# A change to a kernel

A Trainium2 kernel in Tile. Each change is traced through the code before it is run; then its result is given, and at the end why.

## The inputs

From the reference program:

~~~python
D_MODEL = 2048
BATCH = 1
SEQ = 512
DEPTH = 1
CHUNK = 64
MEM_TOKENS = 256
NORM_EPS = 1e-6
GDN_HEAD_DIM = 128
GDN_WIDTH = D_MODEL // 2
GDN_HEADS = GDN_WIDTH // GDN_HEAD_DIM
GDN_CONV = 4
GDN_COLS = 4 * GDN_WIDTH + 2 * GDN_HEADS
RWKV_HEAD_DIM = 64
RWKV_WIDTH = D_MODEL - GDN_WIDTH
RWKV_HEADS = RWKV_WIDTH // RWKV_HEAD_DIM
RWKV_DECAY_RANK = 64
RWKV_AAA_RANK = 64
RWKV_GATE_RANK = 160
RWKV_GN_EPS = 64e-5
RWKV_COLS = 3 * RWKV_WIDTH + RWKV_DECAY_RANK + RWKV_AAA_RANK + RWKV_GATE_RANK
IN_PROJ_COLS = GDN_COLS + RWKV_COLS
XA_HEADS = 4
XA_HEAD_DIM = D_MODEL // XA_HEADS
D_FF = 4 * D_MODEL
kernel_name = "hybrid_gdn_rwkv7_xattn_block"
~~~

The reference program's inputs, by name, type and shape:

~~~text
x: float32 [1, 512, 2048]
mem: float32 [1, 256, 2048]
norm_mix: float32 [1, 2048]
w_in: float32 [1, 2048, 7472]
gdn_conv_w: float32 [1, 4, 3072]
gdn_A_log: float32 [1, 8]
gdn_dt_bias: float32 [1, 8]
gdn_norm_w: float32 [1, 128]
rwkv_mu: float32 [1, 3360]
rwkv_w0: float32 [1, 1024]
rwkv_w2: float32 [1, 64, 1024]
rwkv_a0: float32 [1, 1024]
rwkv_a2: float32 [1, 64, 1024]
rwkv_g2: float32 [1, 160, 1024]
rwkv_k_k: float32 [1, 1024]
rwkv_k_a: float32 [1, 1024]
rwkv_r_k: float32 [1, 16, 64]
rwkv_ln_w: float32 [1, 1024]
rwkv_ln_b: float32 [1, 1024]
w_out: float32 [1, 2048, 2048]
norm_xattn: float32 [1, 2048]
norm_mem: float32 [1, 2048]
xattn_wq: float32 [1, 2048, 2048]
xattn_wk: float32 [1, 2048, 2048]
xattn_wv: float32 [1, 2048, 2048]
xattn_wo: float32 [1, 2048, 2048]
norm_mlp: float32 [1, 2048]
mlp_w_up: float32 [1, 2048, 8192]
mlp_w_down: float32 [1, 8192, 2048]
norm_final: float32 [2048]
~~~

## The kernel

This version passes the check below. Parts that the changes do not touch are left out, as marked.

~~~python
import math
from contextlib import ExitStack
import numpy as np
import concourse.bass as bass
import concourse.tile as tile
from concourse import mybir
F32 = mybir.dt.float32
F32R = mybir.dt.float32r
AF = mybir.ActivationFunctionType
ALU = mybir.AluOpType
AX = mybir.AxisListType
PSUM = bass.MemoryType.PSUM
DRAM = bass.MemoryType.DRAM
P = 128
T = 512
M = 256
KD = 16
GH = 8
NIN = 59
C = math.exp(-0.5)
CST = {}
_off = 0
for _n, _w in (("ident", 128), ("ones", 128), ("bones", 128), ("mA", 128),
               ("lv64", 2 * 64), ("lv128", 3 * 128), ("sneg", 128), ("mbias", 128),
# ... lines 25 to 30 left out
for _n, _w in (("norm_mix", 16), ("norm_xattn", 16), ("norm_mem", 16), ("norm_mlp", 16),
# ... lines 32 to 37 left out
def constants():
# ... lines 39 to 43 left out
    put("ident", np.eye(P))
    put("ones", 1.0)
# ... lines 46 to 54 left out
    put("lv64", np.concatenate([np.tile(level(64, 16 << l), (2, 1)) for l in range(2)], 1))
    put("lv128", np.concatenate([level(128, 16 << l) for l in range(3)], 1))
# ... lines 57 to 60 left out
def build(tc, I, out):
    nc = tc.nc
    V, S, GP, PE = nc.vector, nc.scalar, nc.gpsimd, nc.tensor
    es = ExitStack()
    pc = es.enter_context(tc.tile_pool(name="pc", bufs=1))
    pd = es.enter_context(tc.tile_pool(name="pd", bufs=1, space=DRAM))
    ps = es.enter_context(tc.tile_pool(name="ps", bufs=1, space=PSUM))
    pw = es.enter_context(tc.tile_pool(name="pw", bufs=1))
    pa = es.enter_context(tc.tile_pool(name="pa", bufs=1))
    pq_cm = tc.tile_pool(name="pq", bufs=1)
    pq = pq_cm.__enter__()
    prm = pc.tile([P, NPRM], F32, name="prm")
    nc.sync.dma_start(prm, I["prm"])
    NC0 = 256
    cst0 = pc.tile([P, NC0], F32, name="cst0")
    nc.sync.dma_start(cst0, I["cst"][:, 0:NC0])
    cst = pq.tile([P, NCST - NC0], F32, name="cst")
    nc.sync.dma_start(cst, I["cst"][:, NC0:])
    def K(name):
        o, w = CST[name]
        return cst0[:, o:o + w] if o < NC0 else cst[:, o - NC0:o - NC0 + w]
    def col(name, i=0):
        o, w = PRM[name]
        return prm[:, o + i:o + i + 1]
    def cols(name):
        o, w = PRM[name]
        return prm[:, o:o + w]
    ident, ones, bones = K("ident"), K("ones"), K("bones")
    def cbias(v, nm):
        t = pc.tile([P, 1], F32, name=f"cb_{nm}")
        V.memset(t, float(v))
        return t
    b_eps6 = cbias(1e-6, "e6")
# ... lines 94 to 101 stand in the diff
        S.activation(o, x, AF.Ln, bias=eps, scale=scale)
        if bias is None:
            S.activation(o, o, AF.Exp, scale=-0.5)
        else:
            S.activation(o, o, AF.Exp, scale=-0.5, bias=bias)
    def split(src, hi, lo, gain=None):
        if gain is None:
            S.copy(hi, src)
            V.tensor_tensor(out=lo, in0=src, in1=hi.bitcast(F32), op=ALU.subtract)
        else:
            S.activation(hi, src, AF.Copy, scale=gain)
            V.scalar_tensor_tensor(out=lo, in0=src, scalar=gain, in1=hi.bitcast(F32),
                                   op0=ALU.mult, op1=ALU.subtract)
    NWR, NWS, NY = 3, 2, 6
    wcnt = [0]
    def wload(src):
        wcnt[0] += 1
        raw = pw.tile([P, 1024], F32, tag="wraw", name=f"wraw{wcnt[0]}", bufs=NWR)
        nc.sync.dma_start(raw if len(src.shape) == 2 else raw.rearrange("p (a b) -> p a b", b=P), src)
        hi = pw.tile([P, 1024], F32R, tag="whi", name=f"whi{wcnt[0]}", bufs=NWS)
# ... lines 122 to 136 stand in the diff
    KQd = [pd.tile([P, 1024], F32, name=f"kqd{i}", tag=f"kqd{i}") for i in range(16)]
    VOd = [pd.tile([P, 8, 512], F32, name=f"vod{i}", tag=f"vod{i}") for i in range(4)]
    rstd = pc.tile([P, T], F32, name="rstd")
    pm_cm = tc.tile_pool(name="pm", bufs=1)
    pm = pm_cm.__enter__()
    cnt = [0]
    def tl(tag, w=512, bufs=1, dt=F32, pool=None):
        cnt[0] += 1
        return (pool or pm).tile([P, w], dt, tag=tag, name=f"{tag}_{cnt[0]}", bufs=bufs)
# ... lines 146 to 151 stand in the diff
    for k in range(KD):
        if k == 8:
            pre.append(wload(I["w_in"][0][:, 1024:2048]))
        xr = tl(("gq", "gk", "gv", "gz")[k % 4])
        nc.sync.dma_start(xr, I["xT"][:, k, :])
        hi, lo = act_tile(f"xhi{k}"), act_tile(f"xlo{k}")
        split(xr, hi, lo, col("norm_mix", k))
        xhi.append(hi)
        xlo.append(lo)
        if k == 0:
            S.activation(acc, xr, AF.Square)
        else:
# ... lines 164 to 172 stand in the diff
    hw0, ha0, hka = dp[:, 27:35], dp[:, 35:43], dp[:, 43:51]
    for o, n in ((hw0, "w0"), (ha0, "a0"), (hka, "ka")):
        V.tensor_scalar(out=o, in0=cols(n), scalar1=0.5, scalar2=None, op0=ALU.mult)
    hgnw = dp[:, 148:149]
    V.tensor_scalar(out=hgnw, in0=col("gnw"), scalar1=0.5, scalar2=None, op0=ALU.mult)
    hconv = dp[:, 51:147]
    V.tensor_scalar(out=hconv, in0=cols("conv"), scalar1=0.5, scalar2=None, op0=ALU.mult)
    nA = dp[:, 147:148]
# ... lines 181 to 200 stand in the diff
    shiftmix(0, 0, wa)
    S.activation(wa[0:64, :], wa[0:64, :], AF.Tanh)
    shiftmix(1, 1, sg1)
    S.activation(sg1, sg1, AF.Tanh, scale=0.5)
    V.tensor_scalar(out=sg1, in0=sg1, scalar1=0.5, scalar2=0.5, op0=ALU.mult, op1=ALU.add)
    shiftmix(2, 2, y2)
    S.activation(y2[0:32, :], y2[0:32, :], AF.Tanh, scale=0.5)
    V.tensor_scalar(out=y2[0:32, :], in0=y2[0:32, :], scalar1=0.5, scalar2=0.5,
                    op0=ALU.mult, op1=ALU.add)
    R = tl("gE")
    V.memset(R, 0.0)
    g8 = slice(32, 40)
    b8 = slice(64, 72)
    x_, e_ = short(), short()
    V.tensor_scalar(out=x_[g8, :], in0=y2[g8, :], scalar1=col("dtb")[g8, :], scalar2=None, op0=ALU.add)
    V.scalar_tensor_tensor(out=e_[g8, :], in0=x_[g8, :], scalar=-1.0, in1=x_[g8, :],
                           op0=ALU.mult, op1=ALU.min)
    S.activation(e_[g8, :], e_[g8, :], AF.Exp)
    S.activation(e_[g8, :], e_[g8, :], AF.Ln, bias=b_one[g8, :])
    V.scalar_tensor_tensor(out=x_[g8, :], in0=x_[g8, :], scalar=0.0, in1=e_[g8, :],
                           op0=ALU.max, op1=ALU.add)
    V.tensor_scalar(out=x_[g8, :], in0=x_[g8, :], scalar1=nA[g8, :], scalar2=None, op0=ALU.mult)
    rs128 = tl("E2")
    V.memset(rs128[g8, :], 1.0)
    for c in range(4):
        V.memset(rs128[g8, c * P:c * P + 1], 0.0)
    V.tensor_tensor_scan(out=R[g8, :], data0=rs128[g8, :], data1=x_[g8, :], initial=0.0,
                         op0=ALU.mult, op1=ALU.add)
    R3 = R.rearrange("p (c t) -> p c t", t=P)
    tail = tl("kp")
    t3 = tail.rearrange("p (c t) -> p c t", t=P)
    V.tensor_tensor(out=t3[g8], in0=R3[g8, :, P - 1:P].broadcast_to([8, 4, P]),
                    in1=R3[g8], op=ALU.subtract)
    S.activation(R[96:104, :], tail[g8, :], AF.Exp)
    S.activation(R[b8, :], y2[b8, :], AF.Tanh, scale=0.5)
    V.tensor_scalar(out=R[b8, :], in0=R[b8, :], scalar1=0.5, scalar2=0.5, op0=ALU.mult, op1=ALU.add)
# ... lines 237 to 243 stand in the diff
    hA, hB = slice(0, 64), slice(64, 128)
    WTz = pq.tile([P, 8, P], F32, name="WTz")
# ... lines 246 to 267 stand in the diff
    bg = {}
    def views(z, n):
        full = z.rearrange("(g s) -> g s", s=n * n + n)[:, 0:n * n].rearrange("g (r c) -> r g c", c=n)
        blk = z.rearrange("(q u) -> q u", u=16 * n + 16)[:, 0:16 * n].rearrange(
            "q (r c) -> q r c", c=n)[:, :, 0:16]
        return full, blk
    for n in (64, 128):
        for t in ("T", "U"):
            size = NB[n] * (n * n + n)
            z = pd.tile([size], F32, name=f"bg{n}{t}", tag=f"bg{n}{t}")
            zr = z.rearrange("(r c) -> r c", r=130 if n == 64 else 129)
            for r0 in range(0, zr.shape[0], P):
# ... lines 280 to 286 stand in the diff
        nd = pd.tile([NB[n] * (n * n + n)], F32, name=f"nd{nm}", tag=f"nd{nm}")
        full, blk = views(nd, n)
        store(full)
        s1, s2 = short(512, sh), short(512, sh)
        q = lambda a: a[0:np_].rearrange("p (a b) -> p a b", b=16)
        D, Td, Ud = q(s1[:, 0:256]), q(s1[:, 256:512]), q(s2[:, 0:256])
        nc.scalar.dma_start(D, blk)
        GP.memset(s1[0:np_, 256:512], 0.0)
        GP.memset(s1[0:np_, 256:512:17], 1.0)
        for j in range(15):
            m = 15 - j
            t = s2[0:np_, 256:256 + m * (j + 1)].rearrange("p (a b) -> p a b", b=j + 1)
            GP.tensor_tensor(out=t, in0=D[:, j, j + 1:16].unsqueeze(2).broadcast_to([np_, m, j + 1]),
# ... lines 300 to 306 stand in the diff
            full, blk = views(z, n)
            nc.scalar.dma_start(blk, b)
            if half:
                nc.scalar.dma_start(v(dst)[hA], full[:, 0:8, :])
# ... lines 311 to 316 stand in the diff
            mk = masks[:, l * n:(l + 1) * n].unsqueeze(1).broadcast_to([P, nb, n])
            X = tl(tags[0])
            px = psb(f"{nm}x{l}", mx)
# ... lines 320 to 325 stand in the diff
                p1 = psb(f"{nm}t{l}", mx)
                for c in range(nb):
                    for r in rows:
                        mm(v(p1)[r, c, :], v(Tt)[r, c, :], v(X)[r, c, :])
# ... lines 330 to 351 stand in the diff
        tw = short()
        S.activation(tw, pW, AF.Tanh, scale=0.5, bias=hw0[:, j:j + 1])
        V.tensor_scalar(out=tw, in0=tw, scalar1=-0.5 * C, scalar2=-0.5 * C, op0=ALU.mult, op1=ALU.add)
        Lg = short()
        V.tensor_tensor_scan(out=Lg, data0=K("rst64"), data1=tw, initial=0.0, op0=ALU.mult, op1=ALU.add)
        E1 = pm.tile([P, 8, 65], F32, tag="E1", name=f"E1_{j}", bufs=1)
        V.memset(E1[:, :, 0:1], 1.0)
        S.activation(E1[:, :, 1:65], c3(Lg), AF.Exp)
        E2 = tl("E2")
# ... lines 361 to 376 stand in the diff
        kE = short()
        V.scalar_tensor_tensor(out=kE, in0=kk, scalar=0.5, in1=E2, op0=ALU.mult, op1=ALU.mult)
        AR = pm.tile([P, 8, 2, 64], F32, tag="AR", name=f"AR{j}", bufs=1)
        V.tensor_tensor(out=AR[:, :, 1, :], in0=c3(r_), in1=E1[:, :, 1:65], op=ALU.mult)
        V.scalar_tensor_tensor(out=AR[:, :, 0, :], in0=c3(kk), scalar=-1.0, in1=E1[:, :, 0:64],
                               op0=ALU.mult, op1=ALU.mult)
        for h, a, b in ((hA, 0, 1), (hB, 1, 0)):
            V.scalar_tensor_tensor(out=BK[h, :, a, :], in0=c3(tA)[h], scalar=1.0, in1=c3(kE)[h],
                                   op0=ALU.add, op1=ALU.mult)
            V.tensor_tensor(out=BK[h, :, b, :], in0=c3(kp)[h], in1=c3(E2)[h], op=ALU.mult)
        rk = short()
# ... lines 388 to 393 stand in the diff
        V.tensor_tensor(out=bon, in0=pb, in1=v_, op=ALU.mult)
        flat = lambda a: a.rearrange("p a b -> p (a b)")
        G = []
        for h, nm in ((hA, "A"), (hB, "B")):
            g = pm.tile([P, 8, P], F32, tag=f"G{nm}", name=f"G{nm}{j}", bufs=1)
            for q in range(2):
                pg = psb(f"pg{nm}{j}_{q}")
                for c in range(4):
                    mm(pg[:, c * P:(c + 1) * P], flat(BK[h, q * 4 + c]), flat(AR[h, q * 4 + c]))
                V.tensor_tensor(out=g[:, q * 4:q * 4 + 4, :], in0=pg.rearrange("p (c t) -> p c t", t=P),
                                in1=K("mA").unsqueeze(1).broadcast_to([P, 4, P]), op=ALU.mult)
            G.append(g)
        GA, GB = G
# ... lines 407 to 422 stand in the diff
        for c in range(8):
            for a, b in cross:
                mm(pv[b, CS[c]], v_[a, CS[c]], ident[a, a])
        UV = pm.tile([P, 2, 512], F32, tag="BK", name=f"UV{j}", bufs=1)
        U, VV = UV[:, 0], UV[:, 1]
        S.copy(VV, pv)
        for c in range(8):
            for a, b in heads:
# ... lines 431 to 436 stand in the diff
                mm(pak[b, CS[c]], (GA if a == hB else GB)[a, c, 0:64], VV[a, CS[c]])
        AkV = tl("tA")
        S.copy(AkV, pak)
        for c in range(7):
            for a, b in cross:
                mm(pkv[b, CS[c]], Kt[a, CS[c]], VV[a, CS[c]])
        Qs = tl("Qs")
        V.tensor_tensor(out=c3(Qs)[:, 1:8], in0=c3(pkv)[:, 0:7],
                        in1=lam[:, 0:7].unsqueeze(2).broadcast_to([P, 7, 64]), op=ALU.mult)
        pov = psb(f"pov{j}")
        for c in range(8):
            for a, b in cross:
# ... lines 449 to 455 stand in the diff
                mm(pu[b, CS[c]], Tt[a, c, :], AkV[a, CS[c]])
        V.tensor_copy(U, pu)
        for c in range(1, 8):
            for a, b in heads:
# ... lines 460 to 470 stand in the diff
            if c > 0:
                V.scalar_tensor_tensor(out=Qs[:, nx], in0=Qs[:, CS[c]], scalar=lm, in1=Qs[:, nx],
# ... lines 473 to 481 stand in the diff
                mm(po[b, CS[c]], U[a, CS[c]], (GA if b == hA else GB)[a, c, 64:128], start=c == 7, stop=False)
        for c in range(1, 8):
            for a, b in heads:
# ... lines 485 to 502 stand in the diff
        V.tensor_tensor(out=cen, in0=pg, in1=cen, op=ALU.mult)
        nc.scalar.dma_start(mixd[8 + j], cen)
# ... lines 505 to 512 stand in the diff
            S.activation(a, y[:, 0:512], AF.Copy, scale=cv(0))
            for i in range(1, 4):
                V.scalar_tensor_tensor(out=a, in0=y[:, i:i + 512], scalar=cv(i), in1=a,
                                       op0=ALU.mult, op1=ALU.add)
            t = gsh()
            S.activation(t, a, AF.Tanh)
            o = tl(("gq", "gk", "gv")[s])
# ... lines 520 to 525 stand in the diff
        zs = tl("gz")
        V.scalar_tensor_tensor(out=zs, in0=zt, scalar=1.0, in1=z, op0=ALU.add, op1=ALU.mult)
        c3 = lambda a: a.rearrange("p (c t) -> p c t", t=P)
        nrm = []
# ... lines 530 to 535 stand in the diff
            rsq(rn, pn, 1.0, b_eps6, bias)
            xn = tl(("gkn", "gqn")[len(nrm)])
# ... lines 538 to 546 stand in the diff
        V.tensor_copy(eg.unsqueeze(2), c3(EG)[:, :, P - 1:P])
        for c in range(4):
            cs = slice(c * P, (c + 1) * P)
            V.scalar_tensor_tensor(out=E[:, cs], in0=E[:, cs], scalar=RT[:, c, 0, h:h + 1],
                                   in1=K("mbias"), op0=ALU.subtract, op1=ALU.min)
        S.activation(E, E, AF.Exp)
        Es = tl("gEs")
        GP.tensor_tensor(out=c3(Es), in0=c3(E), in1=K("sneg").unsqueeze(1).broadcast_to([P, 4, P]), op=ALU.mult)
        kb = tl("gk")
        V.tensor_tensor(out=kb, in0=kn, in1=B, op=ALU.mult)
# ... lines 557 to 562 stand in the diff
            mm(pkk[:, cs], kn[:, cs], kb[:, cs])
        for c in range(4):
            cs = slice(c * P, (c + 1) * P)
            mm(pqk[:, cs], kn[:, cs], qn[:, cs])
# ... lines 567 to 585 stand in the diff
            r1 = vb[:, cs]
            if c > 0:
                p1 = psb(f"gs1_{h}_{c}", "scg", 1)
# ... lines 589 to 597 stand in the diff
            mm(p3[:, 0:P], kt[:, cs], vns[:, cs])
            nx = slice((c + 1) * P, (c + 2) * P)
            if c == 0:
                S.copy(Ss[:, nx], p3[:, 0:P])
# ... lines 602 to 607 stand in the diff
            mm(po[:, cs], vns[:, cs], Aq[:, cs], start=True, stop=c == 0)
            if c > 0:
                mm(po[:, cs], Ss[:, cs], qd[:, cs], start=False, stop=True)
        o = gsh()
# ... lines 612 to 617 stand in the diff
        rsq(rs, pn, 1.0 / 128, b_eps6)
        V.tensor_tensor(out=o, in0=o, in1=rs, op=ALU.mult)
# ... lines 620 to 630 stand in the diff
    def btile(nm):
        return pl.tile([P, 512], F32R, tag="actb", name=nm, bufs=32)
    def sl2(w=512):
# ... lines 634 to 670 stand in the diff
            wh, wl = wload(I["wqT"][n][:, g * 1024:(g + 1) * 1024])
            pt = psb(f"kq{n}_{g}", "mm", 2)
            for hh in range(2):
                o = pt[:, hh * M:(hh + 1) * M]
                for d in range(4):
                    k = g * 8 + hh * 4 + d
                    sl = slice((hh * 4 + d) * P, (hh * 4 + d + 1) * P)
                    mm(o, wh[:, sl], khi[k], start=(d == 0), stop=False)
                    mm(o, wh[:, sl], klo[k], start=False, stop=False)
                    mm(o, wl[:, sl], khi[k], start=False, stop=(d == 3))
            ev = sl2()
            S.copy(ev, pt)
            nc.scalar.dma_start(KQd[n][:, g * 512:(g + 1) * 512], ev)
        r = sl2()
        nc.sync.dma_start(r, mixd[n])
        hi, lo = btile(f"oh{n}"), btile(f"ol{n}")
# ... lines 687 to 693 stand in the diff
            for q in range(2):
                wh, wl = wload(I["wo"][g, h][:, q * 1024:(q + 1) * 1024])
                for mt in range(2):
                    for e in range(2):
                        d = q * 2 + e
                        sl = slice(e * 512, e * 512 + 512)
                        vh = vhi[h * 4 + d][:, mt * P:(mt + 1) * P]
                        vl = vlo[h * 4 + d][:, mt * P:(mt + 1) * P]
                        mm(pts[mt], vh, wh[:, sl], start=(d == 0), stop=False)
                        mm(pts[mt], vh, wl[:, sl], start=False, stop=False)
                        mm(pts[mt], vl, wh[:, sl], start=False, stop=(d == 3))
            for mt in range(2):
                ev = sl2()
                S.copy(ev, pts[mt])
                nc.scalar.dma_start(VOd[g][:, h * 2 + mt, :], ev)
    def finish(n, acc):
        if n == 0:
            S.activation(acc, hres[n], AF.Square)
        else:
            sq = sl2()
            S.activation(sq, hres[n], AF.Square)
            V.tensor_tensor(out=acc, in0=acc, in1=sq, op=ALU.add)
    acc = pl.tile([P, T], F32, tag="acc", name="acc1", bufs=1)
    hh_, hl_ = [], []
    for n in range(KD):
        xr = sl2()
        nc.sync.dma_start(xr, I["xT"][:, n, :])
        pt = psb(f"op{n}", "mm", 2)
        gemm(pt, I["w_out"][n], KD, oh, ol)
        V.tensor_tensor(out=hres[n], in0=pt, in1=xr, op=ALU.add)
        hi, lo = act_tile(f"hh{n}"), act_tile(f"hl{n}")
        split(hres[n], hi, lo, col("norm_xattn", n))
        hh_.append(hi)
        hl_.append(lo)
        finish(n, acc)
    pcol = psb("pcol")
    for t in range(4):
        mm(pcol[:, t:t + 1], acc[:, t * P:(t + 1) * P], ones[:, 0:1])
    rcol = pc.tile([P, 4], F32, name="rcol")
    rsq(rcol, pcol[:, 0:4], 1.0 / 2048, b_eps6)
    V.tensor_scalar(out=rcol, in0=rcol, scalar1=512.0 ** -0.5, scalar2=None, op0=ALU.mult)
    nrcol = pc.tile([P, 4], F32, name="nrcol")
    V.tensor_scalar(out=nrcol, in0=rcol, scalar1=-1.0, scalar2=None, op0=ALU.mult)
    phi = [btile(f"phi{m}") for m in range(8)]
    plo = [btile(f"plo{m}") for m in range(8)]
    for g in range(2):
        pts = [psb(f"sc{g}_{t}", ("mm", "mm", "mg", "mg")[t]) for t in range(4)]
        for n2 in range(8):
            cnt[0] += 1
            raw = pw.tile([P, 1024], F32, tag="wraw", name=f"kqr{cnt[0]}", bufs=NWR)
            for i in range(2):
                nc.sync.dma_start(raw[:, i * 512:(i + 1) * 512], KQd[2 * n2 + i][:, g * 512:(g + 1) * 512])
            wh = pw.tile([P, 1024], F32R, tag="whi", name=f"kqh{cnt[0]}", bufs=NWS)
            wl = pw.tile([P, 1024], F32R, tag="wlo", name=f"kql{cnt[0]}", bufs=NWS)
            split(raw, wh, wl)
            for i in range(2):
                n = 2 * n2 + i
# ... lines 751 to 756 left out
        ptr = [[None] * 2 for _ in range(2)]
        probs = []
        for t in range(4):
            for e in range(2):
                s = pts[t][:, e * M:(e + 1) * M]
                mx = pl.tile([P, 1], F32, tag="mx1", name=f"mx{g}_{t}_{e}", bufs=4)
                V.tensor_reduce(out=mx, in_=s, axis=AX.X, op=ALU.max)
                nb = pl.tile([P, 1], F32, tag="nb1", name=f"nb{g}_{t}_{e}", bufs=4)
                V.tensor_tensor(out=nb, in0=mx, in1=nrcol[:, t:t + 1], op=ALU.mult)
                pr = pl.tile([P, 512], F32, tag="actb", name=f"pr{g}_{t}_{e}", bufs=32)[:, 0:M]
                sm = pl.tile([P, 1], F32, tag="sm1", name=f"sm{g}_{t}_{e}", bufs=4)
                S.activation(pr, s, AF.Exp, bias=nb, scale=rcol[:, t:t + 1], accum_out=sm)
                V.reciprocal(out=sm, in_=sm)
                V.tensor_scalar(out=pr, in0=pr, scalar1=sm, scalar2=None, op0=ALU.mult)
                probs.append(pr)
        for e in range(2):
            for mt in range(2):
                pt = psb(f"ptr{g}_{e}_{mt}")
                for t in range(4):
                    PE.transpose(pt[:, t * P:(t + 1) * P], probs[t * 2 + e][:, mt * P:(mt + 1) * P], ident)
                kk = (g * 2 + e) * 2 + mt
                S.copy(phi[kk], pt)
                V.tensor_tensor(out=plo[kk], in0=pt, in1=phi[kk].bitcast(F32), op=ALU.subtract)
    acc = pl.tile([P, T], F32, tag="acc", name="acc2", bufs=1)
    nh_, nl_ = [], []
    for n in range(KD):
        pt = psb(f"at{n}", "mm", 2)
        gemm(pt, VOd[n // 4][:, :, (n % 4) * P:(n % 4 + 1) * P], 8, phi, plo)
        V.tensor_tensor(out=hres[n], in0=hres[n], in1=pt, op=ALU.add)
        hi, lo = act_tile(f"nh{n}"), act_tile(f"nl{n}")
        split(hres[n], hi, lo, col("norm_mlp", n))
        nh_.append(hi)
        nl_.append(lo)
        finish(n, acc)
    pt = psb("pss2")
    mm(pt, ones, acc)
    rsq(rstd, pt, 1.0 / 2048, b_eps6)
    for e in range(8):
        uh, ul = [], []
        for i in range(8):
            pt = psb(f"up{e}_{i}", "mm", 2)
            gemm(pt, I["w_up"][e * 8 + i], KD, nh_, nl_)
            r = sl2()
            S.activation(r, pt, AF.Relu)
            V.tensor_tensor(out=r, in0=r, in1=rstd, op=ALU.mult)
            V.tensor_tensor(out=r, in0=r, in1=r, op=ALU.mult)
            hi, lo = btile(f"uh{e}_{i}"), btile(f"ul{e}_{i}")
            split(r, hi, lo)
            uh.append(hi)
            ul.append(lo)
        for n in range(KD):
            pt = psb(f"dn{e}_{n}", "mm", 2)
            gemm(pt, I["w_dn"][e, n], 8, uh, ul)
            V.tensor_tensor(out=hres[n], in0=hres[n], in1=pt, op=ALU.add)
    acc = pl.tile([P, T], F32, tag="acc", name="acc3", bufs=1)
    for n in range(KD):
        finish(n, acc)
    pt = psb("pss3")
    mm(pt, ones, acc)
    rsq(rstd, pt, 1.0 / 2048, b_eps6)
    for n in range(KD):
        o = sl2()
        V.scalar_tensor_tensor(out=o, in0=hres[n], scalar=col("norm_final", n), in1=rstd,
# ... lines 820 to 822 left out
def layout(inputs):
# ... lines 824 to 828 left out
    d["xT"] = np.ascontiguousarray(a["x"][0].T.reshape(16, P, T).transpose(1, 0, 2))
    d["memT"] = np.ascontiguousarray(a["mem"][0].T.reshape(16, P, M).transpose(1, 0, 2))
# ... lines 831 to 834 left out
    w = a["w_in"][0]
# ... lines 836 to 841 left out
    for j in range(8):
        s = slice(j * P, (j + 1) * P)
        blocks += [w[:, r0:][:, s], w[:, r0 + GW:][:, s], w[:, r0 + 2 * GW:][:, s]]
        blocks += [w[:, i * GW:][:, s] for i in range(4)]
    d["w_in"] = tiles(np.concatenate(blocks, 1))
    prm = np.zeros((P, NPRM), f)
    def put(name, arr, rows=slice(0, P)):
        o, n = PRM[name]
        prm[rows, o:o + n] = arr
    cols = lambda v: v.reshape(-1, P).T
    for n in ("norm_mix", "norm_xattn", "norm_mem", "norm_mlp"):
# ... lines 853 to 862 left out
    put("mu", mt.T)
# ... lines 864 to 870 left out
    put("dtb", a["gdn_dt_bias"][0].reshape(8, 1), slice(32, 40))
    put("alog", a["gdn_A_log"][0].reshape(8, 1), slice(32, 40))
# ... lines 873 to 879 left out
    d["wk"] = tiles(a["xattn_wk"][0])
    d["wv"] = tiles(a["xattn_wv"][0])
    d["wqT"] = tiles(np.ascontiguousarray(a["xattn_wq"][0].T))
# ... lines 883 to 890 left out
def kernel(**inputs):
    import concourse.bacc as bacc
    from concourse.bass_utils import run_bass_kernel_spmd
    arrays = layout(inputs)
    nc = bacc.Bacc("TRN2", target_bir_lowering=False, num_devices=1)
    aps = {n: nc.dram_tensor(f"in_{n}", v.shape, mybir.dt.from_np(v.dtype), kind="ExternalInput").ap()
           for n, v in arrays.items()}
    out = nc.dram_tensor("out_0_dram", (16, P, T), F32, kind="ExternalOutput").ap()
# ... lines 899 to 902 left out
    return np.ascontiguousarray(y.reshape(2048, T).T).reshape(1, T, 2048)
~~~

## The check

Each version is built for the chip and then run in the instruction-level simulator with its race detector on. The run must end, and the outputs must be finite and agree with the reference within bounds. A version can fail by a data race, a semaphore race, a deadlock, NaN or inf, wrong values, a read of memory that it has not written, or a refusal by the build. The simulator fills memory that was never written with NaN and refuses most reads of bytes that still belong to an earlier tile. Tile gives a tile its slot at its first write; tiles of one tag take their slots in the order in which the code first writes them, while other ready work may be reordered; a deadlock over slots is found when the kernel is built. The race detector takes semaphore waits and drains, with what follows from them, as order. Queue order serves between TensorE's matmuls and transposes, except in the row-tile case below; on another engine it does not order a compute instruction's write after an earlier compute instruction's read, whatever the distance. It also counts as data races, when nothing orders them, two engines on one PSUM bank and 32-partition quadrant, reads included; two matmuls from different row tiles of one tiling mode into one bank and quadrant; and two Pool instructions in which different Q7 cores both read or both write the same 16 partitions, the cores being counted from each operand's start partition. A wait on an engine's compute instruction covers its earlier compute instructions. Most reads of SBUF or PSUM bytes last written under another tensor's name are refused, padding included.

## Change 1, to the kernel above

~~~diff
--- before.py
+++ after.py
@@ -94,8 +94,19 @@
     b_gn = cbias(64e-5, "gn")
     b_one = cbias(1.0, "one")
     b_lq = cbias(-0.5 * math.log(128.0), "lq")
+    pet = [0.0]
     def mm(o, l, r, start=True, stop=True):
         PE.matmul(o, l, r, start=start, stop=stop)
+        n, rows = o.free_size(), l.partition_size()
+        if l.dtype == F32R:
+            pet[0] += n * 0.417 + 13.3
+        elif rows < 128 and n < 128:
+            pet[0] += 62
+        else:
+            pet[0] += 2 * max(n * 0.833 + 6, 105)
+    def tr(o, i, idn):
+        PE.transpose(o, i, idn)
+        pet[0] += 110 if i.partition_size() > 64 else 62
     def psb(nm, tag="mx", bufs=2):
         return ps.tile([P, 512], F32, tag=tag, name=nm, bufs=bufs)
     def rsq(o, x, scale, eps, bias=None):
@@ -122,15 +133,21 @@
         lo = pw.tile([P, 1024], F32R, tag="wlo", name=f"wlo{wcnt[0]}", bufs=NWS)
         split(raw, hi, lo)
         return hi, lo
-    def gemm(pt, wsrc, nk, hi, lo, pre=()):
+    def gemm(*a, **k):
+        for _ in gemm_steps(*a, **k):
+            pass
+    def gemm_steps(pt, wsrc, nk, hi, lo, pre=()):
         for h in range(nk // 8):
             wh, wl = pre[h] if h < len(pre) else wload(wsrc[:, h * 1024:(h + 1) * 1024] if nk > 8 else wsrc)
             for kk in range(8):
                 k = h * 8 + kk
                 sl = slice(kk * P, (kk + 1) * P)
                 mm(pt, wh[:, sl], hi[k], start=(k == 0), stop=False)
+                yield
                 mm(pt, wh[:, sl], lo[k], start=False, stop=False)
+                yield
                 mm(pt, wl[:, sl], hi[k], start=False, stop=(k == nk - 1))
+                yield
     def act_tile(nm, dt=F32R):
         return pa.tile([P, 512], dt, tag="act", name=nm, bufs=32)
     mixd = [pd.tile([P, T], F32, name=f"mixd{i}", tag=f"mixd{i}") for i in range(16)]
@@ -146,6 +163,8 @@
     NSH = {"sr": 2, "st": 2, "sg": 3}
     def short(w=512, t="sr"):
         return tl(t, 512, NSH[t])[:, 0:w]
+    manual = tc.manual_schedule(engines={mybir.EngineType.PE})
+    manual.__enter__()
     xhi, xlo = [], []
     acc = tl("r")
     pre = [wload(I["w_in"][0][:, 0:1024])]
@@ -164,9 +183,10 @@
             sq = short()
             S.activation(sq, xr, AF.Square)
             GP.tensor_tensor(out=acc, in0=acc, in1=sq, op=ALU.add)
-    pt = psb("pss")
-    mm(pt, ones, acc)
-    rsq(rstd, pt, 1.0 / 2048, b_eps6)
+    def input_norm():
+        pt = psb("pss")
+        mm(pt, ones, acc)
+        rsq(rstd, pt, 1.0 / 2048, b_eps6)
     dp = pq.tile([P, 149], F32, name="dp")
     omu = dp[:, 0:27]
     V.tensor_scalar(out=omu, in0=cols("mu"), scalar1=-1.0, scalar2=1.0, op0=ALU.mult, op1=ALU.add)
@@ -181,20 +201,25 @@
     S.activation(nA, col("alog"), AF.Exp)
     V.tensor_scalar(out=nA, in0=nA, scalar1=-1.0, scalar2=None, op0=ALU.mult)
     ys = {}
+    ytime = {}
     def inproj(n):
         pt = psb(f"py{n}", "mm", 2)
-        gemm(pt, I["w_in"][n], KD, xhi, xlo, pre if n == 0 else ())
+        yield from gemm_steps(pt, I["w_in"][n], KD, xhi, xlo, pre if n == 0 else ())
         y = tl("y", 515, NY)
         GP.memset(y[:, 0:3], 0.0)
         V.tensor_tensor(out=y[:, 3:515], in0=pt, in1=rstd, op=ALU.mult)
         ys[n] = y
+        ytime[n] = pet[0] + 1500
     def shiftmix(n, mi, o):
         y = ys.pop(n)
         S.activation(o, y[:, 2:514], AF.Copy, scale=col("mu", mi))
         V.scalar_tensor_tensor(out=o, in0=y[:, 3:515], scalar=omu[:, mi:mi + 1],
                                in1=o, op0=ALU.mult, op1=ALU.add)
-    for n in range(3):
-        inproj(n)
+    first = [inproj(n) for n in range(3)]
+    for i, g in enumerate(first):
+        for k, _ in enumerate(g):
+            if i == 1 and k == 20:
+                input_norm()
     wa = pq.tile([P, T], F32, name="wa")
     sg1 = pq.tile([P, T], F32, name="sg1")
     y2 = pq.tile([P, T], F32, name="y2")
@@ -237,7 +262,7 @@
     RT = pq.tile([P, 4, 3, 8], F32, name="RT")
     pt = psb("prt")
     for c in range(4):
-        PE.transpose(pt[:, c * P:(c + 1) * P], R[:, c * P:(c + 1) * P], ident)
+        tr(pt[:, c * P:(c + 1) * P], R[:, c * P:(c + 1) * P], ident)
     V.tensor_copy(RT, pt.rearrange("p (c a b) -> p c a b", a=4, b=32)[:, :, 1:4, 0:8])
     Rd = pd.tile([64, T], F32, name="Rd", tag="Rd")
     nc.scalar.dma_start(Rd, R[32:96, :])
@@ -246,22 +271,6 @@
     BTz = pq.tile([P, 8, P], F32, name="BTz")
     GP.memset(WTz, 0.0)
     GP.memset(BTz, 0.0)
-    macc = tl("k")
-    for k in range(KD):
-        mr = short(256)
-        nc.sync.dma_start(mr, I["memT"][:, k, :])
-        if k == 0:
-            S.activation(macc[:, 0:M], mr, AF.Square)
-        else:
-            sq = short(256)
-            S.activation(sq, mr, AF.Square)
-            V.tensor_tensor(out=macc[:, 0:M], in0=macc[:, 0:M], in1=sq, op=ALU.add)
-    pt = psb("pms")
-    mm(pt[:, 0:M], ones, macc[:, 0:M])
-    mrs0 = short(256)
-    rsq(mrs0, pt[:, 0:M], 1.0 / 2048, b_eps6)
-    mrsd = pd.tile([P, M], F32, name="mrsd", tag="mrsd")
-    nc.scalar.dma_start(mrsd, mrs0)
     NB = {64: 16, 128: 4}
     zb = tl("v")
     V.memset(zb, 0.0)
@@ -280,7 +289,7 @@
                 m = min(P, zr.shape[0] - r0)
                 nc.scalar.dma_start(zr[r0:r0 + m], zb[0:m, 0:zr.shape[1]])
             bg[n, t] = z
-    def inverse(nm, store, NT, n, masks, tags, sh, mx):
+    def inverse_blocks(nm, store, n, tags, sh):
         nb = 512 // n
         np_ = NB[n] * n // 16
         half = n == 64
@@ -300,7 +309,6 @@
                              in1=Td[:, j:j + 1, 0:j + 1].broadcast_to([np_, m, j + 1]), op=ALU.mult)
             GP.tensor_tensor(out=Td[:, j + 1:16, 0:j + 1], in0=Td[:, j + 1:16, 0:j + 1], in1=t, op=ALU.add)
         GP.tensor_copy(Ud, Td.rearrange("p a b -> p b a"))
-        yield
         v = lambda a: a.rearrange("p (c t) -> p c t", t=n)
         Tm, Tt = tl(tags[1]), tl(tags[2])
         for z, b, dst in ((bg[n, "T"], Td, Tm), (bg[n, "U"], Ud, Tt)):
@@ -311,6 +319,11 @@
                 nc.scalar.dma_start(v(dst)[hB], full[:, 8:16, :])
             else:
                 nc.scalar.dma_start(v(dst), full)
+        return Tm, Tt
+    def inverse_levels(nm, Tm, Tt, NT, n, masks, tags, mx):
+        nb = 512 // n
+        half = n == 64
+        v = lambda a: a.rearrange("p (c t) -> p c t", t=n)
         rows = (hA, hB) if half else (slice(0, 128),)
         nlev = n.bit_length() - 5
         for l in range(nlev):
@@ -320,6 +333,7 @@
             for c in range(nb):
                 for r in rows:
                     mm(v(px)[r, c, :], NT(c, r), v(Tm)[r, c, :])
+            yield 1500
             V.tensor_tensor(out=v(X), in0=v(px), in1=mk, op=ALU.mult)
             p2 = psb(f"{nm}u{l}", mx)
             if l < nlev - 1:
@@ -330,22 +344,20 @@
             for c in range(nb):
                 for r in rows:
                     mm(v(p2)[r, c, :], v(X)[r, c, :], v(Tt)[r, c, :])
+            yield 2000 if l < nlev - 1 else 1300
             if l < nlev - 1:
                 V.tensor_tensor(out=Tm, in0=Tm, in1=p1, op=ALU.add)
             V.tensor_tensor(out=Tt, in0=Tt, in1=p2, op=ALU.add)
-        yield v(Tt)
+        return v(Tt)
     def rwkv(j):
-        r_, k_, v_ = tl("r"), tl("k"), tl("v")
         base = 3 + 7 * j
-        shiftmix(base, 3 + 3 * j, r_)
-        shiftmix(base + 1, 4 + 3 * j, k_)
-        shiftmix(base + 2, 5 + 3 * j, v_)
         js = slice(j * P, (j + 1) * P)
         lw, lg = tl("lw", P), tl("lg", 2 * P)
         nc.scalar.dma_start(lw, I["w2a2"][:, js])
         nc.scalar.dma_start(lg[:, 0:P], I["g2a"][:, js])
         nc.scalar.dma_start(lg[0:32, P:2 * P], I["g2b"][:, js])
         c3 = lambda a: a.rearrange("p (c t) -> p c t", t=64)
+        yield 4000
         pW, pA = psb(f"pW{j}"), psb(f"pA{j}")
         mm(pW, lw[0:64, :], wa[0:64, :])
         mm(pA, lw[64:128, :], wa[64:128, :])
@@ -361,16 +373,28 @@
         S.activation(E2, Lg, AF.Exp, scale=-1.0)
         tA = tl("tA")
         S.activation(tA, pA, AF.Tanh, scale=0.5, bias=ha0[:, j:j + 1])
+        yield "y", base + 1
+        k_ = tl("k")
+        shiftmix(base + 1, 4 + 3 * j, k_)
         kp = tl("kp")
         V.tensor_scalar(out=kp, in0=tA, scalar1=-1.0, scalar2=hka[:, j:j + 1], op0=ALU.add, op1=ALU.mult)
         V.scalar_tensor_tensor(out=kp, in0=kp, scalar=1.0, in1=k_, op0=ALU.add, op1=ALU.mult)
         sq = short()
         S.activation(sq, k_, AF.Square, scale=col("kk", j))
+        yield 5000
         pn = psb(f"pn{j}")
         mm(pn, bones, sq)
+        tn = pet[0]
         rsq(sq, pn, 1.0, b_eps6)
         kk = short()
         V.scalar_tensor_tensor(out=kk, in0=k_, scalar=col("kk", j), in1=sq, op0=ALU.mult, op1=ALU.mult)
+        yield "y", base
+        r_ = tl("r")
+        shiftmix(base, 3 + 3 * j, r_)
+        yield "y", base + 2
+        v_ = tl("v")
+        shiftmix(base + 2, 5 + 3 * j, v_)
+        yield "ev", ("po", j - 1)
         lam = tl("lam", 8, 2)
         V.tensor_copy(lam.unsqueeze(2), E1[:, :, 64:65])
         BK = pm.tile([P, 8, 2, 64], F32, tag="BK", name=f"BK{j}", bufs=1)
@@ -388,6 +412,7 @@
         V.tensor_tensor(out=rk, in0=r_, in1=kp, op=ALU.mult)
         BR = short(P)
         V.tensor_scalar(out=BR, in0=bones, scalar1=col("rk", j), scalar2=None, op0=ALU.mult)
+        yield max(tn + 13000 - pet[0], 9000)
         pb = psb(f"pb{j}")
         mm(pb, BR, rk)
         bon = tl("bon")
@@ -407,16 +432,15 @@
         def store(full):
             nc.scalar.dma_start(full[:, 0:8, :], GA[hA, :, 0:64])
             nc.scalar.dma_start(full[:, 8:16, :], GB[hB, :, 0:64])
-        inv = inverse(f"ri{j}", store, lambda c, r: (GA if r == hA else GB)[r, c, 0:64], 64, K("lv64"),
-                      ("k", "r", "E2"), "sr", "mx")
-        next(inv)
+        Tm, Tt = inverse_blocks(f"ri{j}", store, 64, ("k", "r", "E2"), "sr")
+        tinv = pet[0] + 28000
         CS = [slice(c * 64, (c + 1) * 64) for c in range(8)]
         heads = ((hA, hA), (hB, hB))
         cross = ((hB, hA), (hA, hB))
         Kt = tl("Kt")
         for h, x, y, pk in ((hA, 0, hB, psb(f"pk0_{j}")), (hB, 64, hA, psb(f"pk1_{j}"))):
             for c in range(8):
-                PE.transpose(pk[:, CS[c]], flat(BK[h, c]), ident[h, h])
+                tr(pk[:, CS[c]], flat(BK[h, c]), ident[h, h])
             S.copy(BTz[h, :, x:x + 64], c3(pk)[h])
             S.copy(Kt[y], pk[y])
         pv, pat = psb(f"pv{j}"), psb(f"pat{j}")
@@ -431,6 +455,7 @@
                 mm(pat[b, CS[c]], AR[a, c, 0, :], ident[a, a])
         At = tl("At")
         S.copy(At, pat)
+        yield 2500
         pak, pkv = psb(f"pak{j}"), psb(f"pkv{j}")
         for c in range(8):
             for a, b in cross:
@@ -449,7 +474,9 @@
                 mm(pov[b, CS[c]], VV[a, CS[c]], (GA if b == hA else GB)[a, c, 64:128])
         ov = tl("Kt")
         S.copy(ov, pov)
-        Tt = next(inv)
+        yield tinv - pet[0]
+        Tt = yield from inverse_levels(f"ri{j}", Tm, Tt, lambda c, r: (GA if r == hA else GB)[r, c, 0:64],
+                                       64, K("lv64"), ("k", "r", "E2"), "mx")
         pu, pwt = psb(f"pu{j}"), psb(f"pwt{j}")
         for c in range(8):
             for a, b in heads:
@@ -460,11 +487,14 @@
                 mm(pwt[b, CS[c]], At[a, CS[c]], Tt[a, c, :])
         for h, x in ((hA, 0), (hB, 64)):
             S.copy(WTz[h, 1:8, x:x + 64], c3(pwt)[h, 1:8])
+        events.add(("W", j))
+        yield 1500
         for c in range(7):
             if c > 0:
                 p1 = psb(f"rs1_{j}_{c}", "scr", 1)
                 mm(p1[:, 0:64], WTz[:, c, :], Qs[:, CS[c]])
                 V.tensor_tensor(out=U[:, CS[c]], in0=p1[:, 0:64], in1=U[:, CS[c]], op=ALU.add)
+                yield 900
             p3 = psb(f"rs3_{j}_{c}", "scr", 1)
             mm(p3[:, 0:64], BTz[:, c, :], U[:, CS[c]])
             lm, nx = lam[:, c:c + 1], CS[c + 1]
@@ -473,9 +503,11 @@
                                        op0=ALU.mult, op1=ALU.add)
             V.scalar_tensor_tensor(out=Qs[:, nx], in0=p3[:, 0:64], scalar=lm, in1=Qs[:, nx],
                                    op0=ALU.mult, op1=ALU.add)
+            yield 950
         p1 = psb(f"rs1_{j}_7", "scr", 1)
         mm(p1[:, 0:64], WTz[:, 7, :], Qs[:, CS[7]])
         V.tensor_tensor(out=U[:, CS[7]], in0=p1[:, 0:64], in1=U[:, CS[7]], op=ALU.add)
+        yield 900
         po = psb(f"po{j}", "scr", 1)
         for c in range(7, -1, -1):
             for a, b in heads:
@@ -485,18 +517,22 @@
                 mm(po[b, CS[c]], Qs[a, CS[c]], AR[a, c, 1, :], start=False, stop=c == 7)
         o = short(t="st")
         V.tensor_tensor(out=o, in0=po, in1=ov, op=ALU.add)
+        events.add(("po", j))
+        yield 1300
         pmn = psb(f"pmn{j}", "scr", 1)
         mm(pmn, bones, o)
         cen = short(t="st")
         V.scalar_tensor_tensor(out=cen, in0=pmn, scalar=-1.0 / 64, in1=o, op0=ALU.mult, op1=ALU.add)
         sq = short(t="st")
         S.activation(sq, cen, AF.Square)
+        yield 2800
         pvr = psb(f"pvr{j}", "scr", 1)
         mm(pvr, bones, sq)
         rsq(sq, pvr, 1.0 / 64, b_gn)
         V.tensor_tensor(out=cen, in0=cen, in1=sq, op=ALU.mult)
         S.activation(cen, cen, AF.Identity, scale=col("lnw", j), bias=col("lnb", j))
         V.tensor_tensor(out=cen, in0=cen, in1=bon, op=ALU.add)
+        yield 3500
         pg = psb(f"pgt{j}", "scr", 1)
         mm(pg, lg[:, 0:P], sg1, start=True, stop=False)
         mm(pg, lg[0:32, P:2 * P], y2[0:32, :], start=False, stop=True)
@@ -505,8 +541,12 @@
     def gdn(h):
         base = 3 + 7 * h + 3
         gsh = lambda w=512: short(w, "sg")
+        E, B = tl("gE"), tl("gqd")
+        nc.scalar.dma_start(E, Rd[h:h + 1, :].broadcast_to([P, T]))
+        nc.scalar.dma_start(B, Rd[32 + h:33 + h, :].broadcast_to([P, T]))
         silu = []
         for s in range(3):
+            yield "y", base + s
             y = ys.pop(base + s)
             a = gsh()
             cv = lambda i: hconv[:, (s * 8 + h) * 4 + i:(s * 8 + h) * 4 + i + 1]
@@ -520,6 +560,7 @@
             V.scalar_tensor_tensor(out=o, in0=t, scalar=1.0, in1=a, op0=ALU.add, op1=ALU.mult)
             silu.append(o)
         q_, k_, v_ = silu
+        yield "y", base + 3
         z = ys.pop(base + 3)[:, 3:515]
         zt = gsh()
         S.activation(zt, z, AF.Tanh, scale=0.5)
@@ -530,6 +571,7 @@
         for x, bias in ((k_, None), (q_, b_lq)):
             sq = gsh()
             S.activation(sq, x, AF.Square)
+            yield 5000 if x is k_ else 1500
             pn = psb(f"gn{h}_{len(nrm)}", "mg")
             mm(pn, ones, sq)
             rn = gsh()
@@ -538,9 +580,6 @@
             V.tensor_tensor(out=xn, in0=x, in1=rn, op=ALU.mult)
             nrm.append(xn)
         kn, qn = nrm
-        E, B = tl("gE"), tl("gqd")
-        nc.scalar.dma_start(E, Rd[h:h + 1, :].broadcast_to([P, T]))
-        nc.scalar.dma_start(B, Rd[32 + h:33 + h, :].broadcast_to([P, T]))
         EG = tl("gEG")
         S.activation(EG, E, AF.Exp)
         eg = tl("eg", 4, 2)
@@ -557,6 +596,7 @@
         wd, qd = tl("gq"), B
         V.tensor_tensor(out=wd, in0=kb, in1=EG, op=ALU.mult)
         V.tensor_tensor(out=qd, in0=qn, in1=EG, op=ALU.mult)
+        yield 7000
         pkk, pqk = psb(f"pkk{h}", "mg"), psb(f"pqk{h}", "mg")
         for c in range(4):
             cs = slice(c * P, (c + 1) * P)
@@ -567,19 +607,22 @@
         NTm, Aq = tl("gEG"), tl("gAq")
         V.tensor_tensor(out=NTm, in0=pkk, in1=Es, op=ALU.mult)
         V.tensor_tensor(out=Aq, in0=pqk, in1=E, op=ALU.mult)
+        Tm, Tt = inverse_blocks(f"gi{h}", lambda full: nc.scalar.dma_start(full, c3(NTm)), P,
+                                ("gkn", "gk", "gqn"), "sg")
+        tinv = pet[0] + 28000
         pvt, pkt = psb(f"pvt{h}", "mg"), psb(f"pkt{h}", "mg")
         for c in range(4):
             cs = slice(c * P, (c + 1) * P)
-            PE.transpose(pvt[:, cs], v_[:, cs], ident)
+            tr(pvt[:, cs], v_[:, cs], ident)
         for c in range(4):
             cs = slice(c * P, (c + 1) * P)
-            PE.transpose(pkt[:, cs], kn[:, cs], ident)
+            tr(pkt[:, cs], kn[:, cs], ident)
         vb, kt = tl("gv"), tl("gkt")
         V.tensor_tensor(out=c3(vb), in0=c3(pvt), in1=RT[:, :, 1, h:h + 1].broadcast_to([P, 4, P]), op=ALU.mult)
         V.tensor_tensor(out=c3(kt), in0=c3(pkt), in1=RT[:, :, 2, h:h + 1].broadcast_to([P, 4, P]), op=ALU.mult)
-        *_, Tt = inverse(f"gi{h}", lambda full: nc.scalar.dma_start(full, c3(NTm)),
-                     lambda c, r: NTm[:, c * P:(c + 1) * P], P, K("lv128"),
-                     ("gkn", "gk", "gqn"), "sg", "mg")
+        yield tinv - pet[0]
+        Tt = yield from inverse_levels(f"gi{h}", Tm, Tt, lambda c, r: NTm[:, c * P:(c + 1) * P], P,
+                                       K("lv128"), ("gkn", "gk", "gqn"), "mg")
         vns, Ss = tl("gE"), tl("gEs")
         for c in range(4):
             cs = slice(c * P, (c + 1) * P)
@@ -589,9 +632,11 @@
                 mm(p1[:, 0:P], wd[:, cs], Ss[:, cs])
                 r1 = short(P, "sg")
                 V.tensor_tensor(out=r1, in0=vb[:, cs], in1=p1[:, 0:P], op=ALU.subtract)
+                yield 900
             p2 = psb(f"gs2_{h}_{c}", "scg", 1)
             mm(p2[:, 0:P], Tt[:, c, :], r1)
             S.copy(vns[:, cs], p2[:, 0:P])
+            yield 900
             if c == 3:
                 break
             p3 = psb(f"gs3_{h}_{c}", "scg", 1)
@@ -602,6 +647,7 @@
             else:
                 V.scalar_tensor_tensor(out=Ss[:, nx], in0=Ss[:, cs], scalar=eg[:, c:c + 1], in1=p3[:, 0:P],
                                        op0=ALU.mult, op1=ALU.add)
+            yield 900
         po = psb(f"gpo{h}", "scg", 1)
         for c in range(4):
             cs = slice(c * P, (c + 1) * P)
@@ -612,6 +658,7 @@
         S.copy(o, po)
         sq = gsh()
         S.activation(sq, o, AF.Square)
+        yield 2500
         pn = psb(f"gon{h}", "scg", 1)
         mm(pn, ones, sq)
         rs = gsh()
@@ -620,11 +667,100 @@
         ot = gsh()
         V.scalar_tensor_tensor(out=ot, in0=o, scalar=hgnw, in1=zs, op0=ALU.mult, op1=ALU.mult)
         nc.scalar.dma_start(mixd[h], ot)
-    for j in range(8):
-        for i in range(7):
-            inproj(3 + 7 * j + i)
-        rwkv(j)
-        gdn(j)
+    mhi, mlo = [], []
+    mrs = rstd[:, 0:M]
+    def memory():
+        macc = act_tile("macc", F32)
+        for k4 in range(KD // 4):
+            raw = pw.tile([P, 1024], F32, tag="wraw", name=f"memr{k4}", bufs=NWR)
+            nc.sync.dma_start(raw.rearrange("p (a b) -> p a b", b=M), I["memT"][:, k4 * 4:k4 * 4 + 4, :])
+            for i in range(4):
+                if i % 2 == 0:
+                    hi, lo = act_tile(f"mhi{k4}_{i}"), act_tile(f"mlo{k4}_{i}")
+                    half = raw[:, i * M:(i + 2) * M]
+                    if k4 + i == 0:
+                        S.activation(macc, half, AF.Square)
+                    else:
+                        sq = act_tile(f"msq{k4}_{i}", F32)
+                        S.activation(sq, half, AF.Square)
+                        V.tensor_tensor(out=macc, in0=macc, in1=sq, op=ALU.add)
+                c = slice((i % 2) * M, (i % 2) * M + M)
+                split(raw[:, i * M:(i + 1) * M], hi[:, c], lo[:, c], col("norm_mem", 4 * k4 + i))
+                mhi.append(hi[:, c])
+                mlo.append(lo[:, c])
+        yield
+        pt = psb("pms", "mm", 2)
+        mm(pt[:, 0:M], ones, macc[:, 0:M], start=True, stop=False)
+        mm(pt[:, 0:M], ones, macc[:, M:2 * M], start=False, stop=True)
+        rsq(mrs, pt[:, 0:M], 1.0 / 2048, b_eps6)
+    def memproj(nm, w, hs, ls):
+        for n2 in range(8):
+            hi, lo = act_tile(f"{nm}hi{n2}"), act_tile(f"{nm}lo{n2}")
+            for i in range(2):
+                n = 2 * n2 + i
+                pt = psb(f"{nm}p{n}", "mm", 2)[:, 0:M]
+                yield from gemm_steps(pt, w[n], KD, mhi, mlo)
+                h2, l2 = hi[:, i * M:(i + 1) * M], lo[:, i * M:(i + 1) * M]
+                t = rstd[:, M:2 * M]
+                V.tensor_tensor(out=t, in0=pt, in1=mrs, op=ALU.mult)
+                split(t, h2, l2)
+                hs.append(h2)
+                ls.append(l2)
+    khi, klo = [], []
+    events = {("po", -1), ("po", -2)}
+    def filler():
+        for n in range(3, NIN):
+            while len(ys) >= NY:
+                yield "full"
+            yield from inproj(n)
+        yield from memory()
+        yield from memproj("k", I["wk"], khi, klo)
+    fill = filler()
+    chains = []
+    def start(gen, done):
+        chains.append([gen, ("t", pet[0]), done])
+    def ready(c):
+        k, x = c[1]
+        if k == "t":
+            return x
+        if k == "y":
+            return ytime.get(x, math.inf)
+        return pet[0] if x in events else math.inf
+    def advance(c):
+        try:
+            r = next(c[0])
+            c[1] = r if isinstance(r, tuple) else ("t", pet[0] + r)
+        except StopIteration:
+            chains.remove(c)
+            events.add(c[2])
+    nr, ng = 1, 1
+    start(rwkv(0), ("r", 0))
+    start(gdn(0), ("g", 0))
+    filling = True
+    while chains or nr < 8 or ng < 8:
+        if nr < 8 and ("W", nr - 1) in events:
+            start(rwkv(nr), ("r", nr))
+            nr += 1
+        if ng < 8 and ("g", ng - 1) in events:
+            start(gdn(ng), ("g", ng))
+            ng += 1
+        due = [c for c in chains if ready(c) <= pet[0]]
+        if due:
+            advance(due[0])
+            continue
+        if filling:
+            try:
+                if next(fill) != "full":
+                    continue
+            except StopIteration:
+                filling = False
+        c = min(chains, key=ready)
+        assert ready(c) < math.inf
+        pet[0] = max(pet[0], ready(c))
+        advance(c)
+    for _ in fill:
+        pass
+    manual.__exit__(None, None, None)
     pm_cm.__exit__(None, None, None)
     pq_cm.__exit__(None, None, None)
     pl = es.enter_context(tc.tile_pool(name="pl", bufs=1, reuse_waits="tile"))
@@ -634,37 +770,6 @@
         cnt[0] += 1
         return pl.tile([P, 512], F32, tag="sl", name=f"sl{cnt[0]}", bufs=4)[:, 0:w]
     hres = [pl.tile([P, T], F32, tag=f"h{k}", name=f"h{k}", bufs=1) for k in range(16)]
-    mrs = act_tile("mrs", F32)[:, 0:M]
-    nc.sync.dma_start(mrs, mrsd)
-    mhi, mlo = [], []
-    for k4 in range(KD // 4):
-        raw = pw.tile([P, 1024], F32, tag="wraw", name=f"memr{k4}", bufs=NWR)
-        r3 = raw.rearrange("p (a b) -> p a b", b=M)
-        nc.sync.dma_start(r3, I["memT"][:, k4 * 4:k4 * 4 + 4, :])
-        for i in range(4):
-            k = 4 * k4 + i
-            V.scalar_tensor_tensor(out=r3[:, i, :], in0=r3[:, i, :], scalar=col("norm_mem", k), in1=mrs,
-                                   op0=ALU.mult, op1=ALU.mult)
-        for i2 in range(2):
-            hi, lo = act_tile(f"mhi{k4}_{i2}"), act_tile(f"mlo{k4}_{i2}")
-            split(raw[:, i2 * 512:(i2 + 1) * 512], hi, lo)
-            mhi += [hi[:, 0:M], hi[:, M:2 * M]]
-            mlo += [lo[:, 0:M], lo[:, M:2 * M]]
-    def memproj(nm, w):
-        hs, ls = [], []
-        for n2 in range(8):
-            hi, lo = act_tile(f"{nm}hi{n2}"), act_tile(f"{nm}lo{n2}")
-            for i in range(2):
-                n = 2 * n2 + i
-                pt = psb(f"{nm}p{n}", "mm", 2)[:, 0:M]
-                gemm(pt, w[n], KD, mhi, mlo)
-                h2, l2 = hi[:, i * M:(i + 1) * M], lo[:, i * M:(i + 1) * M]
-                S.copy(h2, pt)
-                V.tensor_tensor(out=l2, in0=pt, in1=h2.bitcast(F32), op=ALU.subtract)
-                hs.append(h2)
-                ls.append(l2)
-        return hs, ls
-    khi, klo = memproj("k", I["wk"])
     oh, ol = [], []
     for n in range(KD):
         for g in range(2):
@@ -687,7 +792,9 @@
         split(r, hi, lo)
         oh.append(hi)
         ol.append(lo)
-    vhi, vlo = memproj("v", I["wv"])
+    vhi, vlo = [], []
+    for _ in memproj("v", I["wv"], vhi, vlo):
+        pass
     for g in range(4):
         for h in range(4):
             pts = [psb(f"vo{g}_{h}_{mt}", ("mm", "mg")[h % 2]) for mt in range(2)]
~~~

### Trace

1. Hunks in order.
 - Helpers: `pet`, a Python clock in `mm`; `tr` wraps the transpose.
 - `gemm` now drains the generator `gemm_steps`, which yields after each matmul.
 - `manual_schedule` for PE is entered before the input loop.
 - The input norm moves into `input_norm()` (PSUM tag "mx", tile `acc` of tag "r", writes `rstd`).
 - `inproj` becomes a generator; three of them are drained in a loop that calls `input_norm()`.
 - The memory norm block goes (`macc`, `mrs0`, `mrsd`).
 - `inverse` splits into `inverse_blocks` and `inverse_levels`.
 - `rwkv` and `gdn` become generators; the `tl("k")`, `tl("r")`, `tl("v")`, `gE` and `gqd` allocations move.
 - `memory`, `filler` and the chain loop are new, and `memproj` moves up and becomes a generator (tag "act", 32 slots; `mrs = rstd[:, 0:M]`).
 - The old memory code after `pl` opens is removed; the v projection drains `memproj`.

2. `mm` and `tr`. `n` and `rows` feed only `pet`. The instructions are the former ones with the same operands. The transposes read `R`, `BK`, `v_` and `kn` as before. Nothing changes in data.

3. `gemm_steps`. For `nk` = 16 it makes 2 x 8 x 3 = 48 matmuls and 48 yields. The first has `start=(k == 0)`; the last has `stop=(k == nk - 1)` at k = 15. Interleaved groups live in separate PSUM tiles, so one group's start flag does not clear another group's bits: per the Trainium skill's page on PSUM the clearing covers one bank by the quadrants written, and two tiles take two banks. `gemm(*a, **k)` exhausts it for the later callers. This part is consistent.

4. The moved input norm. Who writes `rstd` before its first read? The tile is made by `rstd = pc.tile([P, T], F32, name="rstd")`. Formerly `rsq(rstd, pt, 1.0 / 2048, b_eps6)` stood straight after the input loop. Now that line is in the body of `input_norm()`, whose only call is under `if i == 1 and k == 20`.

5. The driving loop by hand: `first = [inproj(n) for n in range(3)]` creates generators and runs nothing.
 - i = 0: `for k, _ in enumerate(g)` resumes g0. k runs 0 to 47, one per matmul. The condition needs i == 1, so no call is made.
 - At the 49th resumption `gemm_steps` ends and `yield from` returns. The tail of `inproj(0)` executes: `y = tl("y", 515, NY)`, `GP.memset(y[:, 0:3], 0.0)`, and `V.tensor_tensor(out=y[:, 3:515], in0=pt, in1=rstd, op=ALU.mult)`. StopIteration follows only after that.
 - i = 1: k = 0 to 19 emit matmuls; at k = 20 `input_norm()` is called and `rstd` is written for the first time.
 - The tail of `inproj(1)` and, at i = 2, that of `inproj(2)` read the written `rstd`.
 So the multiply for `ys[0]` is emitted before any instruction that writes `rstd`.

6. Can the order be mended afterwards? Dependencies are recorded instruction by instruction as they are emitted. When the multiply is recorded, `rstd` has no writer, so there is no read-after-write edge to the later `rsq`. The later write becomes a write after this read, which puts `rsq` behind the multiply. Manual scheduling covers only `mybir.EngineType.PE`, while the multiply is on VectorE and the two activations of `rsq` are on ScalarE. A reordering that placed `rsq` first would break that recorded edge.

7. Might another write to `rstd` come first? The printed lines up to there write `acc`, the `xhi`/`xlo` tiles, `dp`, `omu`, the halved parameters and `nA`, among others, and none of them writes `rstd`. `mrs = rstd[:, 0:M]` and the slice `rstd[:, M:2 * M]` are used only in `memory` and `memproj`, after input projection 58. No printed line fills `rstd` earlier. The multiply needs 512 columns of bytes that were never written, and the tile has not even received its slot, since a slot comes with the first write. This suspicion stands. If the read were not refused, y0 would be made from bytes that were never written and pass through `shiftmix(0, 0, wa)` into `wa`.

8. Tag "act" in the remaining change. The x tiles hold 32 slots until projection 58. Then `memory` takes macc (1), hi/lo (4 x 2 x 2 = 16) and msq (7): 24 tiles. The k projection takes 16. The msq tiles and macc are dead by then, so 16 + 16 = 32 are live at most. Slots come from a free pool, so this fits.

9. `lg` has one buffer. `rwkv(j+1)` starts after `("W", j)` and queues a DMA into "lg", while `mm(pg, lg[:, 0:P], sg1, ...)` of j comes later. Does PE wait for itself? Between those points the j+1 matmuls read `lw`, `wa`, `bones` and `BR`, none of them the new `lg`. The DMA can be placed after the release; no cycle arises from it.

10. `bon` has one buffer. `pb` of j+1 waits for `max(tn + 13000 - pet[0], 9000)` after the `("po", j)` gate, while the read of `bon` in j comes nominally 1300 + 865 + 2800 later, about 5000. Chain j also precedes j+1 in `chains`. A gdn step costs at most about 2700, from the pkk/pqk products and the transposes, and then waits 28000. The margin holds in normal trips. `BK`, `AR`, `Qs`, `Kt`, `GA` and `GB` of j+1 come after the gate, and their j readers in `po` are already emitted. `k`, `r`, `E2` and `tA` of j are last read by the pu and pwt matmuls, before `("W", j)`.

11. The memory norm. `split` with gain norm_mem and a later product by `mrs` after the matmul equals the old scaling, as the row statistic is per token column. The sum over the two halves of `macc` uses two accumulating matmuls. `mrs` occupies `rstd[:, 0:M]` only after the last input projection, and `rstd` is rewritten before the MLP. Values agree.

12. Weighing. The read of `rstd` in the tail of `inproj(0)` is certain on every schedule and is met at the first projection. The forecast is a refused read of memory without a writer, at build or at its first access; a race is less fitting since no earlier write exists.

Verdict before the run: it reads memory that it has not written, or goes out of bounds (chance of passing: 3 in 100).

### Result

The version read memory that it had not written, or went out of bounds.

~~~text
RuntimeError: Attempt to read data for sbuf tensor rstd_122 (id: 13) accessed memory that's uninitialized
~~~

## Trying a fix

Step 5 found it: `rstd_122` in the message is the tile `rstd`, read by the closing multiply of `inproj(0)` before the call under `i == 1 and k == 20`. The norm must be emitted before that tail; the last of 48 yields, `k == 47`, is the latest such point.

~~~diff
--- before.py
+++ after.py
@@ -219,5 +219,5 @@
     for i, g in enumerate(first):
         for k, _ in enumerate(g):
-            if i == 1 and k == 20:
+            if i == 0 and k == 47:
                 input_norm()
     wa = pq.tile([P, T], F32, name="wa")
~~~

At `k == 47` all 48 matmuls of projection 0 are emitted, its tail is not, so `rsq` writes all 512 columns of `rstd` before the three multiplies. The norm's PSUM tile has tag "mx", apart from "mm", and `acc` needs nothing from later matmuls, so no wait cycle arises. The main risk is a fault hidden so far in the long interleaving: one-buffer tags, or a data race. The gates and `lg`, `bon` and "act" counts read clean, which favours a pass. Chance of passing: 77 in 100.

The patched version passed the check.

The run confirms that the norm ahead of the projection 0 tail removes the refusal; no run tested the change's other hunks alone, and the patched version was not run on a chip. The patch cures the fault. It gives up the norm's place behind 21 matmuls of projection 1, which now follow it on PE. A call straight before the driving loop would also serve, giving up more.

## Why change 1 failed

The rule comes from the code and the message: a tile must be written, in emission order, before it is read. Before the change, the norm stood straight after the input loop, ahead of all projections. A chip would be harmed too (not run): y0 would be scaled by leftover SBUF bytes, and `shiftmix(0, 0, wa)` carries it into `wa`, which every `rwkv(j)` uses.

The trace in hindsight. Step 5 decided it, by running the generator's tail at the 49th resumption; steps 6 and 7 closed the alternatives.

Step 10 is false: "1300 + 865 + 2800 later, about 5000" leaves out the `pvr` matmul. That matmul precedes the read of `bon` and adds another 865, giving 5830, still below 9000. Its "then waits 28000" is also off: `tinv` is taken before the eight transposes, at 110 each, so the wait that follows them is 27120. Its last sentence names the wrong readers for `k` and `r`: these are `X` and `Tm`, last read by matmuls of `inverse_levels`. The `pu` and `pwt` matmuls read `Tt` (tag `E2`), `AkV` (tag `tA`) and `At`. All of these reads still come before `("W", j)`.

Step 9's list of what the j+1 matmuls read is too short. The nominal waits put `pb` of j+1 at 9000 after the gate and `pgt` of j at 9330 after `("po", j)`. The step that emits `pb` runs on without a yield into matmuls on `BK`, `AR` and `v_`. None of these is the new `lg`, so its conclusion holds.

Step 6's account of how dependencies are recorded was not in the printed code, but the message bears out its result. The steps 8 to 11 doubts on slots, `lg`, `bon` and the memory norm are settled for the simulator by the patched version, which keeps those lines. The trace left no second fault open.

To carry over. When a producer is moved to a point partway through the stepping of Python generators, step each generator past its last yield, because the tail runs on the resumption that raises StopIteration. Check that the first consumer in any tail is emitted after the producer.
